# A change to a kernel

A Trainium2 kernel in Tile. Each change is traced through the code before it is run; then its result is given, and at the end why.

## The inputs

From the reference program:

~~~python
D_MODEL = 1024
BATCH = 1
SEQ = 1024
DEPTH = 1
N_META = 16
HEAD_DIM = 64
MIX_WIDTH = D_MODEL
W_A = MIX_WIDTH // 2
W_B = MIX_WIDTH - W_A
N_HEADS_A = W_A // HEAD_DIM
N_HEADS_B = W_B // HEAD_DIM
CONV_A_WIDTH = 3
CONV_B_WIDTH = 31
IN_PROJ_WIDTH = 3 * W_A + 2 * W_B
D_FF = ((8 * D_MODEL // 3 + 255) // 256) * 256
RMS_EPS = 1e-6
LN_EPS = 1e-5
kernel_name = "hybrid_shortconv_conformer_block"
_drawn_inputs = setup_inputs
def setup_inputs(seed: int = 0) -> dict:
    key = jax.random.key(seed)
    ks = jax.random.split(key, 20)
    f32 = jnp.float32
    def nrm(k, shape, scale):
        return jax.random.normal(k, shape, f32) * scale
    def gain(k, n):
        return jnp.ones((DEPTH, n), f32) + 0.05 * jax.random.normal(k, (DEPTH, n), f32)
    return {
        "x": jax.random.normal(ks[0], (BATCH, SEQ, D_MODEL), f32),
        "meta_tokens": nrm(ks[1], (N_META, D_MODEL), 1.0),
        "pre_mix_norm": gain(ks[2], D_MODEL),
        "w_in": nrm(ks[3], (DEPTH, D_MODEL, IN_PROJ_WIDTH), D_MODEL ** -0.5),
        "conv_a_w": nrm(ks[4], (DEPTH, CONV_A_WIDTH, W_A), CONV_A_WIDTH ** -0.5),
        "conv_b_w": nrm(ks[5], (DEPTH, CONV_B_WIDTH, W_B), CONV_B_WIDTH ** -0.5),
        "conv_b_bias": nrm(ks[6], (DEPTH, W_B), 0.02),
        "ln_b_gain": gain(ks[7], W_B),
        "ln_b_bias": nrm(ks[8], (DEPTH, W_B), 0.02),
        "w_out": nrm(ks[9], (DEPTH, MIX_WIDTH, D_MODEL), MIX_WIDTH ** -0.5),
        "post_mix_norm": gain(ks[10], D_MODEL),
        "pre_ffn_norm": gain(ks[11], D_MODEL),
        "w_gate": nrm(ks[12], (DEPTH, D_MODEL, D_FF), D_MODEL ** -0.5),
        "w_up": nrm(ks[13], (DEPTH, D_MODEL, D_FF), D_MODEL ** -0.5),
        "w_down": nrm(ks[14], (DEPTH, D_FF, D_MODEL), D_FF ** -0.5),
        "post_ffn_norm": gain(ks[15], D_MODEL),
    }
def setup_inputs(seed=0):
    import zlib
    import numpy as np
    out = dict(_drawn_inputs(seed))
    spreads = {}
    factors = {'conv_b_bias': 3.372, 'ln_b_bias': 6.503}
    for name, (base, spread) in spreads.items():
        noise = np.random.default_rng([zlib.crc32(name.encode()), seed]).standard_normal(out[name].shape)
        drawn = base * np.exp(spread * noise) if base else spread * noise
        out[name] = __import__('jax').numpy.asarray(drawn.astype(out[name].dtype))
    for name, factor in factors.items():
        out[name] = (out[name] * factor).astype(out[name].dtype)
    return out
~~~

## The kernel

This version passes the check below. Parts that the changes do not touch are left out, as marked.

~~~python
from contextlib import ExitStack
import concourse.bass as bass
import concourse.tile as tile
from concourse import mybir
from concourse.masks import make_identity
from concourse._compat import with_exitstack
F32 = mybir.dt.float32
F32R = mybir.dt.float32r
AF = mybir.ActivationFunctionType
ALU = mybir.AluOpType
PSUM = bass.MemoryType.PSUM
P = 128
D = 1024
SEQ = 1024
META = 16
PAD = 4
TT = PAD + META + SEQ
T3 = TT // 3
CA = 3
CB = 31
TC = SEQ + CA - 1
C3 = TC // 3
G0 = CB - 1 - META - PAD
DFF = 2816
KD = D // P
NF = DFF // P
NP = NF // 2
HALF = SEQ // 2
RMS_EPS = 1e-6
LN_EPS = 1e-5
RSCALE = -0.5
HEAD = (1, 8, 8, 8)
O_CA = 0
O_CB = O_CA + 4 * CA
O_CBB = O_CB + 4 * CB
O_LG = O_CBB + 4
O_LB = O_LG + 4
NPAR = O_LB + 4
LINE = 16
FILL = 104
NE = CB // 2 + 1
def lines(n):
    return -(-n // LINE) * LINE
@with_exitstack
def hybrid_block(ctx: ExitStack, tc: tile.TileContext, xT, x, w_first, w_in, w_out, w_gate, w_up, w_down, par, g_post, g_ffn, g_out, out):
    nc = tc.nc
    const = ctx.enter_context(tc.tile_pool(name="const", bufs=1))
    dram = ctx.enter_context(tc.tile_pool(name="dram", bufs=1, space=bass.MemoryType.DRAM))
    edge = ctx.enter_context(tc.tile_pool(name="edge", bufs=1, side="right"))
    edge.tile([P, 120], F32, name="edge")
    wp = ctx.enter_context(tc.tile_pool(name="wp", bufs=3))
    sm = ctx.enter_context(tc.tile_pool(name="sm", bufs=2))
    tp = ctx.enter_context(tc.tile_pool(name="tp", bufs=5))
    fill = ctx.enter_context(tc.tile_pool(name="fill", bufs=1))
    fill.tile([P, FILL], F32, name="fill")
    bp = ctx.enter_context(tc.tile_pool(name="bp", bufs=2))
    xs_ = ExitStack()
    xa = xs_.enter_context(tc.tile_pool(name="xa", bufs=8))
    p1 = ExitStack()
    gp = p1.enter_context(tc.tile_pool(name="gp", bufs=4))
    ct = p1.enter_context(tc.tile_pool(name="ct", bufs=2))
    fs = ExitStack()
    fp = fs.enter_context(tc.tile_pool(name="fp", bufs=1, side="right"))
    pa = ExitStack()
    aux = pa.enter_context(tc.tile_pool(name="aux", bufs=2, space=PSUM))
    px = ExitStack()
    ps1 = px.enter_context(tc.tile_pool(name="ps1", bufs=2, space=PSUM))
    order_ = ExitStack()
    order_.enter_context(tc.manual_schedule())
    ident = const.tile([P, P], F32, name="ident")
    ones = const.tile([P, P], F32R, name="ones")
    of = ones.bitcast(F32)
    nc.vector.memset(of, 1.0 / 512.0)
    pw = aux.tile([P, 512], F32, tag="a", name="warm")
    for n in (P,) * 7 + (P // 2,):
        nc.tensor.matmul(pw[:, :n], of, of[:, :n], start=True, stop=True)
    par_ = const.tile([P, lines(NPAR)], F32, name="pr")
    pr = par_[:, :NPAR]
    wsum = const.tile([P, 4, NE], F32, name="wsum")
    def big(name, dt=F32R, pool=None):
        return (pool or xg).tile([P, 4 * HALF], dt, tag="x", name=name)
    def row(pool, tag, name, n, dt=F32, **k):
        return pool.tile([P, n], dt, tag=tag, name=name, **k)
    def blocks(t):
        return t[:, : 4 * HALF].rearrange("p (a b) -> p a b", a=4)
    def mm3(o, lh, ll, rh, rl, start, stop, again=False):
        nc.tensor.matmul(o, lh, rh, start=start, stop=False, skip_group_check=again)
        nc.tensor.matmul(o, lh, rl, start=False, stop=False, skip_group_check=again)
        nc.tensor.matmul(o, ll, rh, start=False, stop=stop, skip_group_check=again)
# ... lines 90 to 92 left out
    def table(f):
        nc.scalar.activation(eps[:, 2:3], eps[:, 0:1], f)
    def rsqrt_n(ss, inv_n, e, n, name):
        v, s, t, r = (sm.tile([P, 16], F32, tag=c, name=f"{c}_{name}")[:, :n] for c in ("v", "s", "tt", "r"))
        at = eps[:, 0:1] if e == RMS_EPS else eps[:, 1:2]
        nc.scalar.activation(s, ss, AF.Abs_reciprocal_sqrt, scale=inv_n, bias=at)
        nc.vector.tensor_scalar(v, ss, inv_n, e, op0=ALU.mult, op1=ALU.add)
        nc.vector.tensor_tensor(t, s, s, op=ALU.mult)
        nc.vector.tensor_tensor(t, t, v, op=ALU.mult)
        nc.vector.scalar_tensor_tensor(r, t, 3.0, s, op0=ALU.subtract, op1=ALU.mult)
        return r
    xhb = [xa.tile([P, 2 * TT], F32R, tag="x", name=f"xh{j}").rearrange("p (a b) -> p a b", a=2) for j in range(4)]
    xlb = [xa.tile([P, 2 * TT], F32R, tag="x", name=f"xl{j}").rearrange("p (a b) -> p a b", a=2) for j in range(4)]
    xh = [xhb[k // 2][:, k % 2, :] for k in range(KD)]
    xl = [xlb[k // 2][:, k % 2, :] for k in range(KD)]
    UNITS = [(c, a) for a in range(1, 4) for c in "gv"] + [(c, a) for a in range(4) for c in "chb"]
    BASE = {"b": 0, "c": 4, "h": 8, "v": 12, "g": 16}
    raw_w, split_w = {}, {}
    def load_unit(u, cuts=(slice(0, D),)):
        ws = raw_w[u] = wp.tile([P, D], F32, tag="ws", name=f"ws_{u[0]}{u[1]}")
        for c in cuts:
            nc.sync.dma_start(ws[:, c], w_in[BASE[u[0]] + u[1]][:, c])
    def split_unit(u, eng=None):
        wh, wl = (wp.tile([P, D], F32R, tag=t, name=f"{t}_{u[0]}{u[1]}") for t in ("wh", "wl"))
        nc.scalar.copy(wh, raw_w[u])
        (eng or nc.gpsimd).tensor_tensor(wl, raw_w[u], wh.bitcast(F32), op=ALU.subtract)
        split_w[u] = [t.rearrange("p (k c) -> p k c", k=KD) for t in (wh, wl)]
    wu = {}
    def load_o(k):
        raw_w["o", k] = wp.tile([P, D], F32, tag="ws", name=f"ws_o{k}")
        nc.sync.dma_start(raw_w["o", k], w_out[k])
    def split_o(k, eng=None):
        if k in (3, 4):
            wu[k] = [held[k - 3][:, q, :] for q in range(2)]
        else:
            wu[k] = [wp.tile([P, D], F32R, tag=t, name=f"{t}_o{k}") for t in ("wh", "wl")]
        nc.scalar.copy(wu[k][0], raw_w["o", k])
        (eng or nc.vector).tensor_tensor(wu[k][1], raw_w["o", k], wu[k][0].bitcast(F32), op=ALU.subtract)
    def third(j):
        return slice(max(j * T3 - PAD, 0), (j + 1) * T3 - PAD)
    def load_x(k, cuts=(slice(None),)):
        t = row(gp, "g", f"xs{k}", G0 + TT)[:, G0 + PAD :] if k in (5, 6) else row(tp, "t", f"xs{k}", TT)[:, PAD:]
        for c in cuts:
            nc.sync.dma_start(t[:, c], xT[k][:, c])
        return t
    sa = [row(gp, "g", f"sa{j}", G0 + TT)[:, G0 + PAD :] for j in range(2)]
    def round_x(k, c=slice(None)):
        nc.scalar.activation(xh[k][:, PAD:][:, c], xs[k][:, c], AF.Copy, scale=mix[:, k : k + 1])
    def rest_x(k, c=slice(None)):
        nc.vector.scalar_tensor_tensor(xl[k][:, PAD:][:, c], xs[k][:, c], mix[:, k : k + 1], xh[k][:, PAD:][:, c].bitcast(F32), op0=ALU.mult, op1=ALU.subtract)
    def square_x(k):
        nc.scalar.activation(sa[k] if k < 2 else xs[k], xs[k], AF.Square)
    def add_x(k):
        nc.vector.tensor_tensor(sa[k % 2], sa[k % 2], xs[k], op=ALU.add)
    xs = {}
    FIRST = [("g", 0), ("v", 0), ("g", 1)]
    NU = len(FIRST) * P
    CUTS = [(0, 1), (1, 2), (2, 3), (3, 5), (5, 8)]
    raw_f = [bp.tile([P, 2 * SEQ], F32, tag="x", name=f"wf{i}") for i in range(2)]
    mix = raw_f[0][:, :KD]
    fh, fl = (fp.tile([P, KD * NU], F32R, tag=t, name=t) for t in ("fh", "fl"))
    for i, u in enumerate(FIRST):
        split_w[u] = [t.rearrange("p (k c) -> p k c", k=KD)[:, :, i * P : (i + 1) * P] for t in (fh, fl)]
    def first_raw(i):
        k0, k1 = CUTS[i]
        o = KD + k0 * NU if k0 < 5 else 0
        return raw_f[k0 // 5][:, o : o + (k1 - k0) * NU]
    def load_first(i, eng=None):
        k0, k1 = CUTS[i]
        if i:
            (eng or nc.sync).dma_start(first_raw(i), w_first[:, KD + k0 * NU : KD + k1 * NU])
        else:
            (eng or nc.sync).dma_start(raw_f[0][:, : KD + NU], w_first[:, : KD + NU])
    def split_first(i, lo=True, hi=True, eng=None):
        c = slice(CUTS[i][0] * NU, CUTS[i][1] * NU)
        if hi:
            (eng or nc.scalar.copy)(fh[:, c], first_raw(i))
        if lo:
            nc.vector.tensor_tensor(fl[:, c], first_raw(i), fh[:, c].bitcast(F32), op=ALU.subtract)
# ... lines 172 to 221 left out
    def mm_k(p, w, k, t0, n, parts):
        for j in range(parts) if isinstance(parts, int) else parts:
            ts_ = slice(t0 + j * n, t0 + (j + 1) * n)
            mm3(p[:, j, :n], w[0][:, k], w[1][:, k], xh[k][:, ts_], xl[k][:, ts_], k == 0, k == KD - 1)
    pu = {(c, 0): ps1.tile([P, 3, 512], F32, tag="p", name=f"p_{c}0") for c in "gv"}
    pg1 = aux.tile([P, 512], F32, tag="a", name="p_g1a")
    def mm_first(u, k, parts=(0, 1, 2)):
        p = pg1.rearrange("p (a b) -> p a b", a=1) if u == FIRST[2] else pu[u]
        mm_k(p, split_w[u], k, 0, T3, (0,) if u == FIRST[2] else parts)
# ... lines 231 to 243 left out
    def three(t):
        return t.rearrange("p (a b) -> p a b", a=3)
# ... lines 246 to 256 left out
    def root_x():
        ss = pu["v", 1] = ps1.tile([P, 3, 512], F32, tag="p", name="p_v1")
# ... lines 259 to 274 left out
    def gate(a):
        sg[a] = row(tp, "t", f"sg{a}", TT)
        if a == 1:
            nc.vector.tensor_tensor(sg[a][:, :T3], pg1[:, :T3], rB[:, :T3], op=ALU.mult)
        j = a == 1
        nc.vector.tensor_tensor(three(sg[a])[:, j:], pu["g", a][:, j:, :T3], rB3[:, j:], op=ALU.mult)
        nc.scalar.activation(sg[a], sg[a], AF.Sigmoid)
        nc.gpsimd.tensor_tensor(sg[a], sg[a], rB, op=ALU.mult)
    def new_g(a):
        eo = row(gp, "g", f"g{a}", G0 + TT).rearrange("p (r n) -> p r n", r=2)
        nc.gpsimd.memset(eo[:, :, : G0 // 2], 0.0)
        gpad[a] = eo[:, 0], eo[:, 1]
        return eo[:, :, G0 // 2 :]
    def value(a):
        o3 = new_g(a)
        n = T3 // 2
        for i in range(3):
            nc.vector.tensor_tensor(o3[:, :, i * n : (i + 1) * n], pu["v", a][:, i, :T3].rearrange("p (n r) -> p r n", r=2), three(sg[a])[:, i].rearrange("p (n r) -> p r n", r=2), op=ALU.mult)
    zt = [bp.tile([P, 2, SEQ], F32, tag="x", name=f"z{a}") for a in range(2)]
# ... lines 294 to 296 left out
    def halves_of(a):
        return z[a][:, :HALF], z[a][:, HALF:]
    def conv_head(a, between=None):
        if HEAD[a] > 1:
            ze, zo = halves_of(a)
            o = gpad[a][1]
            nc.scalar.activation(zo, o[:, :HALF], AF.Identity, scale=wc(a, 0), bias=pr[:, O_CBB + a : O_CBB + a + 1])
            for i in range(1, HEAD[a]):
                t = ct.tile([P, HALF], F32, tag="ct", name=f"ct{a}{i}")
                nc.scalar.activation(t, o[:, i : i + HALF], AF.Copy, scale=wc(a, i))
                nc.gpsimd.tensor_tensor(zo, zo, t, op=ALU.add)
                if between and i == 4:
                    between()
    dd = {}
    def differences(a):
        e, o = gpad[a]
        dd[a] = ct.tile([P, (G0 + TT) // 2], F32, tag="d", name=f"d{a}")
        nc.gpsimd.tensor_tensor(dd[a], e, o, op=ALU.subtract)
        nc.gpsimd.tensor_tensor(e[:, 1:], e[:, 1:], o[:, :-1], op=ALU.subtract)
    def taps(src, w, first, n, init, acc, out):
        for i in range(first, n):
            nc.vector.scalar_tensor_tensor(out if i == n - 1 else acc, src[:, i : i + HALF], w(i), init if i == first else acc, op0=ALU.mult, op1=ALU.add)
            yield
    def by_turns(*gens):
        gens = list(gens)
        while gens:
            for g in gens[:]:
                if next(g, None) is None and g.gi_frame is None:
                    gens.remove(g)
                else:
                    yield
    def conv(a):
        e, o = gpad[a]
        ze, zo = halves_of(a)
        both = aux.tile([P, 512], F32, tag="a", name=f"ac{a}")
        if HEAD[a] > 1:
            nc.scalar.copy(both, zo)
        else:
            nc.scalar.activation(both, o[:, :HALF], AF.Identity, scale=wc(a, 0), bias=pr[:, O_CBB + a : O_CBB + a + 1])
        yield from taps(o, lambda i: wc(a, i), HEAD[a], NE, both, both, both)
        ae = aux.tile([P, 512], F32, tag="a", name=f"ae{a}")
        yield from by_turns(taps(dd[a], lambda i: wb(a, 2 * i), 0, NE, both, ae, ze), taps(e[:, 1:], lambda i: wb(a, 2 * i + 1), 0, NE - 1, both, both, zo))
    def all_taps():
        for a in range(4):
            yield from conv(a)
    conv_taps = all_taps()
    def tap(n):
        for i in range(n):
            next(conv_taps, None)
    yh, yl = [None] * 8, [None] * 8
    T0 = PAD + META
    rC = r2[:, T0 - CA + 1 :]
    rS = rB[:, T0:]
    cs, cv = {}, {}
    wa = lambda a, j: pr[:, O_CA + a * CA + j : O_CA + a * CA + j + 1]
    side_of = lambda a: nc.vector if a == 3 else nc.gpsimd
    def after_c(a):
        cs[a] = row(tp, "t", f"cs{a}", TT)[:, :TC]
        nc.scalar.copy(three(cs[a]), pu["c", a][:, :, :C3])
        side_of(a).tensor_tensor(cs[a], cs[a], rC, op=ALU.mult)
    def after_h(a):
        nc.vector.tensor_tensor(three(cs[a]), pu["h", a][:, :, :C3], three(cs[a]), op=ALU.mult)
        cv[a] = row(tp, "t", f"cv{a}", TT)[:, :SEQ]
        nc.scalar.activation(cv[a], cs[a][:, 0:SEQ], AF.Copy, scale=wa(a, 0))
        for j in range(1, CA):
            u = row(tp, "t", f"u{a}{j}", TT)[:, :SEQ]
            nc.scalar.activation(u, cs[a][:, j : j + SEQ], AF.Copy, scale=wa(a, j))
            side_of(a).tensor_tensor(cv[a], cv[a], u, op=ALU.add)
        side_of(a).tensor_tensor(cv[a], cv[a], rS, op=ALU.mult)
    def after_b(a):
        yh[a], yl[a] = (yap.tile([P, SEQ], F32R, tag="y", name=f"y{c}{a}") for c in "hl")
        for q in range(2):
            s = slice(q * HALF, (q + 1) * HALF)
            nc.vector.tensor_tensor(cv[a][:, s], pu["b", a][:, q, :], cv[a][:, s], op=ALU.mult)
        nc.scalar.copy(yh[a], cv[a])
        if a < 3:
            tap(3)
            rest_y(a)
    def rest_y(a):
        nc.vector.tensor_tensor(yl[a], cv[a], yh[a].bitcast(F32), op=ALU.subtract)
    after = {"g": gate, "v": value, "c": after_c, "h": after_h, "b": after_b}
    GEO = {"g": (0, T3, 3), "v": (0, T3, 3), "c": (T0 - CA + 1, C3, 3), "h": (T0 - CA + 1, C3, 3), "b": (T0, HALF, 2)}
    LN = [(hf, a) for hf in range(2) for a in range(4)]
    hs_ = [slice(hf * HALF, (hf + 1) * HALF) for hf in range(2)]
    ln = {}
    def add_up(srcs, mids, outs):
        for q in range(3):
            for hf in range(2):
                nc.vector.tensor_tensor(outs[hf] if q == 2 else mids[hf], srcs(hf, 0) if q == 0 else mids[hf], srcs(hf, q + 1), op=ALU.add)
    def two_parts(ts, hs, ls):
        for t, h, l in zip(ts, hs, ls):
            nc.scalar.copy(h, t)
            nc.vector.tensor_tensor(l, t, h.bitcast(F32), op=ALU.subtract)
    def mean(ps, hs, ls):
        for p, h, l in zip(ps, hs, ls):
            nc.tensor.matmul(p, ones, h, start=True, stop=False)
            nc.tensor.matmul(p, ones, l, start=False, stop=True)
    def ln_sum():
        ln["zs"] = [ct.tile([P, HALF], F32, tag="ct", name=f"zs{hf}") for hf in range(2)]
        ln["sp"] = [aux.tile([P, 512], F32, tag="a", name=f"zp{hf}") for hf in range(2)]
        add_up(lambda hf, a: z[a][:, hs_[hf]], ln["sp"], ln["zs"])
        ln["zh"] = [ct.tile([P, (G0 + TT) // 2], F32R, tag="d", name=f"zh{hf}")[:, :HALF] for hf in range(2)]
        zl = row(gp, "g", "zl", G0 + TT, F32R)
        ln["zl"] = [zl[:, c] for c in hs_]
        two_parts(ln["zs"], ln["zh"], ln["zl"])
    def ln_mean():
        ln["pm"] = [aux.tile([P, 512], F32, tag="a", name=f"pm{hf}") for hf in range(2)]
# ... lines 404 to 410 left out
        ln["sp"] = [aux.tile([P, 512], F32, tag="a", name=f"qp{hf}") for hf in range(2)]
        ln["sh"], ln["sl"] = [[ct.tile([P, n], F32R, tag=t, name=f"s{c}{hf}")[:, :HALF] for hf in range(2)] for c, t, n in (("h", "d", (G0 + TT) // 2), ("l", "ct", HALF))]
        add_up(lambda hf, a: ln["sq"][hf, a], ln["sp"], [ln["sq"][hf, 0] for hf in range(2)])
        two_parts([ln["sq"][hf, 0] for hf in range(2)], ln["sh"], ln["sl"])
    def ln_var():
        ln["pv"] = [aux.tile([P, 512], F32, tag="a", name=f"pv{hf}") for hf in range(2)]
        mean(ln["pv"], ln["sh"], ln["sl"])
        for hf in range(2):
            s, s2, pv = ln["sq"][hf, 1], ln["sq"][hf, 2], ln["pv"][hf]
            nc.scalar.activation(s, pv, AF.Abs_reciprocal_sqrt, bias=eps[:, 1:2])
            nc.scalar.activation(s2, s, AF.Square)
            nc.vector.scalar_tensor_tensor(s2, pv, LN_EPS, s2, op0=ALU.add, op1=ALU.mult)
            nc.vector.scalar_tensor_tensor(pv, s2, 3.0, s, op0=ALU.subtract, op1=ALU.mult)
        table(AF.Silu)
    def ln_apply():
        for a in range(4):
            for hf in range(2):
                zz = z[a][:, hs_[hf]]
                nc.vector.scalar_tensor_tensor(zz, zz, RSCALE, ln["pv"][hf], op0=ALU.mult, op1=ALU.mult)
            nc.scalar.activation(z[a], z[a], AF.Silu, scale=pr[:, O_LG + a : O_LG + a + 1], bias=pr[:, O_LB + a : O_LB + a + 1])
    gB = {}
    def gains():
        for name, src in (("post", g_post), ("ffn", g_ffn)):
            t = row(tp, "t", f"gB_{name}", TT)[:, :D]
            nc.sync.dma_start(t, src.broadcast_to([P, D]))
            gB[name] = t
    def scale_gains():
        for t in gB.values():
            nc.scalar.mul(t, t, RSCALE)
    def start_g():
        root_x()
        nc.gpsimd.tensor_tensor(r2, rB, rB, op=ALU.mult)
        nc.vector.tensor_tensor(sg[0], sg[0], rB, op=ALU.mult)
        nc.scalar.activation(sg[0], sg[0], AF.Sigmoid)
        nc.vector.tensor_tensor(sg[0], sg[0], rB, op=ALU.mult)
        o3 = new_g(0)
        nc.vector.tensor_tensor(o3, vs.rearrange("p (n r) -> p r n", r=2), sg[0].rearrange("p (n r) -> p r n", r=2), op=ALU.mult)
        differences(0)
    def some(*fs):
        return lambda: [f() for f in fs]
    def begin(a, n, between=None):
        def f():
            differences(a)
            tap(n)
            conv_head(a, between)
        return f
    taps_ = {1: 13, 3: 14, 5: 14, 7: 16, 9: 10, 10: 16, 11: 14}
    LEAD_IN = {i: (lambda n=n: tap(n)) for i, n in taps_.items()}
    LEAD_IN.update({2: begin(1, 14), 4: begin(2, 14, lambda: split_unit(UNITS[6])), 6: some(lambda: conv_head(3), lambda: tap(14)), 8: some(lambda: differences(3), lambda: tap(14))})
    LEAD_IN.update({12: lambda: tap(40), 13: ln_sum, 16: ln_apply, 17: gains})
    AT = {(0, 2): start_g, (14, 1): ln_mean, (15, 3): ln_var}
    for i, u in enumerate(UNITS):
# ... lines 463 to 468 left out
        else:
            split_o(0, nc.gpsimd)
        if i + 2 < len(UNITS):
            load_unit(UNITS[i + 2])
        else:
            load_o(i + 2 - len(UNITS))
        if i:
            after[UNITS[i - 1][0]](UNITS[i - 1][1])
        LEAD_IN.get(i, lambda: None)()
        if u not in pu:
            pu[u] = ps1.tile([P, 3, 512], F32, tag="p", name=f"p_{u[0]}{u[1]}")
        p = pu[u]
        for k in range(KD):
            AT.get((i, k), lambda: None)()
            mm_k(p, split_w[u], k, *(GEO[u[0]] if i else (0, T3, (1, 2))))
        if i == 0:
            fs.close()
            ya = ExitStack()
            yap = ya.enter_context(tc.tile_pool(name="yap", bufs=8, side="right"))
    assert next(conv_taps, 0) == 0
    split_o(1, nc.gpsimd)
    load_o(2)
    after_b(3)
# ... lines 492 to 496 left out
    xg = ctx.enter_context(tc.tile_pool(name="xg", bufs=8, reuse_waits="tile"))
    se = ctx.enter_context(tc.tile_pool(name="se", bufs=2))
    p2 = ExitStack()
    hp = p2.enter_context(tc.tile_pool(name="hp", bufs=3))
    jp = ya.enter_context(tc.tile_pool(name="jp", bufs=2))
    banks = [ctx.enter_context(tc.tile_pool(name=f"b{i}", bufs=1, space=PSUM, reuse_waits="tile")) for i in range(8)]
    def bank(i, name):
        return banks[i].tile([P, 512], F32, tag="p", name=name)
    OUT_BANKS = [(2, 3), (7, 4), (5, 6)]
    held = [xg.tile([P, 2, D], F32R, tag="x", name=f"w_o{k}") for k in (3, 4)]
    for a in range(4):
        if a % 2 == 0:
            yb = [big(f"yb{c}{a}").rearrange("p (a b) -> p a b", a=2) for c in "hl"]
        yh[4 + a], yl[4 + a] = (t[:, a % 2, :] for t in yb)
        oh, ol = (t[4 + a].rearrange("p (n r) -> p r n", r=2) for t in (yh, yl))
        z2 = z[a].rearrange("p (r n) -> p r n", r=2)
        nc.scalar.copy(oh, z2)
# ... lines 514 to 517 left out
    hd = [dram.tile([P, D], F32, tag=f"hd{i}", name=f"hd{i}") for i in range(KD)]
    def leave_psum(i, p, s1, col):
        jk = jp.tile([P, D], F32, tag="jk", name=f"jk{i}", bufs=3)
        for q in range(2):
            d = slice(q * 512, (q + 1) * 512)
            sq = jp.tile([P, 512], F32, tag="sq", name=f"sq{i}{q}")
            nc.scalar.activation(sq, p[q], AF.Square, accum_out=s1[:, 4 * q + col : 4 * q + col + 1])
            nc.vector.tensor_tensor(jk[:, d], p[q], gB["post"][:, d], op=ALU.mult)
        return jk
    raw = {}
    def residual_x(i):
        h = hp.tile([P, D], F32, tag="h", name=f"h{i}")
        nc.sync.dma_start(h, x[i * P : (i + 1) * P, :])
        return h
    def norms(grp, left, s1, hs, between=None, first=None):
        n_ = len(grp)
        v = sm.tile([P, 16], F32, tag="s2", name=f"pm{grp[0]}")
        nc.vector.tensor_tensor(v[:, :n_], s1[:, 0:n_], s1[:, 4 : 4 + n_], op=ALU.add)
        r = rsqrt_n(v[:, :n_], 1.0 / D, RMS_EPS, n_, f"pm{grp[0]}")
        if first:
            first()
        v2 = sm.tile([P, 16], F32, tag="s2", name=f"pf{grp[0]}")
        n = {}
        for q, i in enumerate(grp):
            nc.vector.scalar_tensor_tensor(hs[i], left[i], r[:, q : q + 1], hs[i], op0=ALU.mult, op1=ALU.add)
            n[i] = row(tp, "t", f"hn{i}", TT)[:, :D]
            nc.scalar.activation(n[i], hs[i], AF.Square, accum_out=v2[:, q : q + 1])
            nc.sync.dma_start(hd[i], hs[i])
        if between:
            between()
        r = rsqrt_n(v2[:, :n_], 1.0 / D, RMS_EPS, n_, f"pf{grp[0]}")
        for q, i in enumerate(grp):
            nc.vector.scalar_tensor_tensor(n[i], hs[i], r[:, q : q + 1], gB["ffn"], op0=ALU.mult, op1=ALU.mult)
        return n
    def turn(i, n, at=(0, 1)):
        c = slice((i % 4) * P, (i % 4 + 1) * P)
        for q in range(2):
            pt = bank(at[q], f"pt{i}_{q}")
            for k in range(4):
                nc.tensor.transpose(pt[:, k * P : (k + 1) * P], n[:, (4 * q + k) * P : (4 * q + k + 1) * P], ident)
            p4 = pt.rearrange("p (a b) -> p a b", a=4)
            nc.scalar.copy(raw[q, i // 4][:, :, c], p4)
            if (q, i // 4) == (0, 0):
                nc.scalar.copy(B11[0][:, :, c], p4)
                nc.vector.tensor_tensor(B11[1][:, :, c], p4, B11[0][:, :, c].bitcast(F32), op=ALU.subtract)
    xd = {i: dram.tile([P, D], F32, tag=f"xd{i}", name=f"xd{i}") for i in range(3)}
    def send(i, n, t):
        nc.vector.transpose(t.rearrange("p (j k q) -> p j k q", j=4, k=8), n.rearrange("p (k j q) -> p j k q", k=8, j=4))
        nc.sync.dma_start(xd[i], t)
    def fetch(i, n):
        for j in range(4):
            src = xd[i].rearrange("(i r) (j x) -> j r i x", i=4, j=4)[j]
            nc.sync.dma_start(n[32 * j : 32 * j + 32].rearrange("r (i x) -> r i x", i=4), src)
    def receive(i, n):
        c = slice(i * P, (i + 1) * P)
        split4 = lambda t: t[:, :, c].rearrange("p k (i q) -> p k i q", i=4)
        for q in range(2):
            n4 = n.rearrange("p (i k q) -> p k i q", i=4, k=8)[:, 4 * q : 4 * q + 4]
            if q == 0:
                nc.scalar.copy(split4(B11[0]), n4)
                nc.vector.tensor_tensor(split4(B11[1]), n4, split4(B11[0]).bitcast(F32), op=ALU.subtract)
            nc.scalar.copy(split4(raw[q, 0]), n4)
    st = None
    free = [5, 6, 7, 4, 0, 1, 2, 3]
    def piece(name):
        return st.tile([P, 512], F32, tag="s", name=name)
    def add(o, a, b, eng=None):
        (eng or nc.vector).tensor_tensor(o, a, b, op=ALU.add)
    def sub(o, a, b, eng=None):
        (eng or nc.vector).tensor_tensor(o, a, b, op=ALU.subtract)
    def mul(o, a, b, eng=None):
        (eng or nc.vector).tensor_tensor(o, a, b, op=ALU.mult)
    n_ops = [0]
    def operand_hi(src, name, place=None):
        pool, tag = place or (wp, ("wh", "wl")[n_ops[0] % 2])
        t = pool.tile([P, 2, 512], F32R, tag=tag, name=f"op_{name}", bufs=3)
        if not place:
            n_ops[0] += 1
        nc.scalar.copy(t[:, 0, :], src)
        return t
    def halves(f, o, a, b):
        for h in range(2):
            s = slice(2 * h, 2 * h + 2)
            f(o[:, s, :], a[:, s, :], b[:, s, :])
    names = ("A11", "A12", "A22", "S1", "S2", "S3", "S4")
    gd = {n: [dram.tile([P, 2, 512], F32R, tag=f"gd{n}_{j}", name=f"gd{n}_{j}") for j in range(NP)] for n in names}
    class Pair:
        def __init__(self, j):
            self.j, self.u, self.pb, self.at, self.v = j, {}, {}, {}, {}
            if j > 2:
                for i in range(2):
                    self.load(i)
        def load(self, i, ms=(0, 1)):
            j = self.j
            for m, src in [(m, (w_gate, w_up)[m]) for m in ms]:
                if i == 1 or ((m, j % 2) == (0, 0) if j > 1 else (m, j) == (1, 1)):
                    t = row(tp, "t", f"u{j}{m}{i}", TT)[:, :D]
                else:
                    t = wp.tile([P, D], F32, tag="ws", name=f"u{j}{m}{i}")
                nc.sync.dma_start(t, src[i * NP + j])
                self.u[m, i] = t
        def a_side(self, n, m):
            a11, a12 = self.u[m, 0][:, :512], self.u[m, 0][:, 512:]
            if n not in (1, 2):
                a21, a22 = self.u[m, 1][:, :512], self.u[m, 1][:, 512:]
            if n == 1:
                s = a11
            elif n == 6:
                add(a21, a21, a22)
                sub(a11, a21, a11)
                s = a11
            elif n == 2:
                s = a12
            elif n == 5:
                s = a21
            elif n == 7:
                sub(a21, a22, a11)
                s = a21
            elif n == 3:
                sub(a12, a12, a11)
                s = a12
            else:
                s = a22
            return s
        def product(self, n, ops):
            where = {1: "x1", 2: "x1", 6: "y1", 5: "y2", 7: "x2", 4: "x2", 3: "y3"}[n]
            for m in range(2):
                if n not in (2, 4):
                    self.at[where, m] = free.pop(0)
                    self.pb[where, m] = bank(self.at[where, m], f"{where}{self.j}{m}")
                p = self.pb[where, m]
                ks = [slice(k * P, (k + 1) * P) for k in range(4)]
                if n == 6 and self.j == 0:
                    for q, (l, r) in enumerate(((0, 0), (1, 0), (0, 1))):
                        for k in range(4):
                            nc.tensor.matmul(p, ops[m][:, l, ks[k]], X[n][r][:, k, :], start=q == 0 and k == 0, stop=q == 2 and k == 3)
                    continue
                for k in range(4):
                    mm3(p, ops[m][:, 0, ks[k]], ops[m][:, 1, ks[k]], X[n][0][:, k, :], X[n][1][:, k, :], n not in (2, 4) and k == 0, k == 3, n in (2, 4))
            def left():
                for m in range(2):
                    self.leave(n, m, self.pb[where, m])
                    if n not in (1, 7):
                        free.append(self.at[where, m])
            return left
        def leave(self, n, m, p):
            v, j = self.v, self.j
            if n == 1:
                v["U2", m] = piece(f"U2{j}{m}") if j % 2 else se.tile([P, 512], F32, tag="s", name=f"U2{j}{m}")
# ... lines 667 to 669 left out
            elif n == 2:
# ... lines 671 to 673 left out
                else:
                    mul(v["G11"], p, v["G11"])
            elif n == 5:
                v["U4", m] = piece(f"U4{j}{m}")
                add(v["U4", m], p, v["U2", m])
            elif n == 7:
                v["C22", m] = piece(f"C22{j}{m}")
# ... lines 681 to 685 left out
            else:
                add(v["U2", m], p, v["U2", m])
                self.glu("U2", m)
                if m == 1 and 1 < j < NP - 1:
                    self.sums(nc.gpsimd)
        def glu(self, c, m):
            v = self.v
            if m == 0:
                nc.scalar.activation(v[c, 0], v[c, 0], AF.Silu)
            else:
                mul(v[c, 0], v[c, 0], v[c, 1], None if (self.j, c) == (NP - 1, "U2") else nc.gpsimd)
        def split(self, *names):
            for name in names:
                t, o = self.v.pop(name), gd[name][self.j]
                hi = HI[0][:, n_hi[0] % 4, :]
                n_hi[0] += 1
                nc.scalar.copy(hi, t)
                sub(t.bitcast(F32R), t, hi.bitcast(F32))
                nc.sync.dma_start(o[:, 0, :].bitcast(F32), hi.bitcast(F32))
                nc.sync.dma_start(o[:, 1, :].bitcast(F32), t)
        def sums(self, eng=None):
            v = self.v
            v["A11"], v["A12"], v["S3"], v["A22"] = v["G11"], v["U2", 0], v["U4", 0], v["C22", 0]
            v["S1"] = piece(f"GS1{self.j}")
            add(v["S1"], v["S3"], v["A22"], eng)
            sub(v["S3"], v["A11"], v["S3"], eng)
            v["S2"] = piece(f"GS2{self.j}")
            sub(v["S2"], v["S1"], v["A11"], eng)
            v["S4"] = piece(f"GS4{self.j}")
            sub(v["S4"], v["A12"], v["S2"], eng)
            for k in [k for k in v if k not in names]:
                del v[k]
    def group(grp, ks, at):
        pm = {i: [bank(b, f"po{i}{q}") for q, b in enumerate(OUT_BANKS[j])] for j, i in enumerate(grp)}
        def mm(i, k):
            c = slice(i * P, (i + 1) * P)
            for q in range(2):
                d = slice(q * 512, (q + 1) * 512)
                mm3(pm[i][q], yh[k][:, c], yl[k][:, c], wu[k][0][:, d], wu[k][1][:, d], k == ks[0], k == ks[-1])
        for s, k in enumerate(ks[:-2]):
            at.get(s, lambda: None)()
            for i in grp:
                mm(i, k)
        at.get(6, lambda: None)()
        for i in grp:
            for k in ks[-2:]:
                mm(i, k)
        s1 = sm.tile([P, 16], F32, tag="s1", name=f"s1_{grp[0]}")
        return s1, {i: leave_psum(i, pm[i], s1, q) for q, i in enumerate(grp)}
    def ahead(k=None, n=None):
        def f():
            if k is not None:
                split_o(k)
            if n is not None:
                load_o(n)
        return f
    up, middle = list(range(KD)), [5, 6, 7, 3, 4, 0, 1, 2]
    load_o(4)
    hs = {i: residual_x(i) for i in (0, 1, 2)}
    pairs = {j: Pair(j) for j in range(3)}
    s1, left = group((0, 1, 2), up, {0: ahead(3, 5), 1: ahead(4, 6), 2: lambda: [ahead(5, 7)(), scale_gains(), table(AF.Abs_reciprocal_sqrt)], 3: ahead(6, 0), 4: ahead(7, 1), 6: ahead(None, 2)})
    B11 = [blocks(big(f"B11{j}", pool=bp)) for j in "hl"]
    for q in range(2):
        raw[q, 0] = blocks(big(f"raw{q}0", F32))
    hn = norms((0, 1, 2), left, s1, hs)
    for i in range(3):
        send(i, hn[i], left[i])
    for i in range(3):
        fetch(i, hn[i])
    def turns(*grp, at=(0, 1)):
        return lambda: [turn(i, hn.pop(i), at if q else (0, 1)) for q, i in enumerate(grp)]
    def back(i):
        return lambda: receive(i, hn.pop(i))
    hs = {i: residual_x(i) for i in (3, 4, 5)}
    s1, left = group((3, 4, 5), middle, {1: ahead(0, 5), 2: ahead(1, 6), 3: lambda: [ahead(2, 7)(), back(0)()], 4: back(1), 5: back(2)})
    hn = norms((3, 4, 5), left, s1, hs)
    n_hi = [0]
    X = {1: B11}
    def t1_sum(i):
        c = slice(i * P, (i + 1) * P)
        r11, r12 = raw[0, 0], raw[0, 1]
        sub(r11[:, :, c], r12[:, :, c], r11[:, :, c])
    def t2_sum(i):
        c = slice(i * P, (i + 1) * P)
        sub(T2r[:, :, c], r22[:, :, c], r11[:, :, c])
    def t2_hi(i):
        c = slice(i * P, (i + 1) * P)
        nc.scalar.copy(X[6][0][:, :, c], T2r[:, :, c])
    def t2_lo(i):
        c = slice(i * P, (i + 1) * P)
        sub(X[6][1][:, :, c], T2r[:, :, c], X[6][0][:, :, c].bitcast(F32))
    def split_lo(o, src):
        for h in range(2):
            s = slice(2 * h, 2 * h + 2)
            sub(o[1][:, s, :], src[:, s, :], o[0][:, s, :].bitcast(F32))
    def pair(name, pools):
        return [blocks(big(f"{name}{j}", pool=p)) for j, p in zip("hl", pools)]
    def copy_hi(o, src):
        for h in range(2):
            s = slice(2 * h, 2 * h + 2)
            nc.scalar.copy(o[0][:, s, :], src[:, s, :])
    order = [(j, n) for n in (1, 2, 6, 5, 7, 3, 4) for j in range(2)]
    order += [(j, n) for j in range(2, NP) for n in (1, 6, 2, 5, 7, 3, 4)]
    made, sums = {}, {}
    LEAD = 2
    def a_side(s, *places):
        if s >= len(order) or s in made:
            return
        j, n = order[s]
        if j > 1 and n == 1 and j + 1 < NP:
            pairs[j + 1] = Pair(j + 1)
        src = sums.pop(s, None) or [pairs[j].a_side(n, m) for m in range(2)]
        t = [operand_hi(src[m], f"{n}_{j}{m}", places[m] if places else None) for m in range(2)]
        for m in range(2):
            sub(t[m][:, 1, :], src[m], t[m][:, 0, :].bitcast(F32))
        made[s] = t
    def pairs_load():
        split_o(7)
        pairs[1].load(0, (0,))
    def early():
        for q in range(2):
            raw[q, 1] = blocks(big(f"raw{q}1", F32))
        turns(4, 5, at=(5, 6))()
        pairs[1].load(0, (1,))
        for i in range(2):
            t1_sum(i)
        a_side(0)
        a_side(1, (hp, "h"), (jp, "jk"))
    hs = {i: residual_x(i) for i in (6, 7)}
    s1, left = group((6, 7), up, {1: ahead(5), 2: lambda: [split_o(6), pairs[0].load(0)], 3: pairs_load, 5: turns(3), 6: early})
    r11, r21, r12, r22 = raw[0, 0], raw[1, 0], raw[0, 1], raw[1, 1]
    X[2] = pair("B21", (None, None))
    T2r = blocks(big("T2r", F32))
    results = {s: pairs[order[s][0]].product(order[s][1], made.pop(s)) for s in range(2)}
    def between():
        pairs[0].load(1)
        results[0]()
        split_lo(X[2], r21)
        a_side(2)
    hn = norms((6, 7), left, s1, hs, between, lambda: copy_hi(X[2], r21))
    del left, hs
    table(AF.Silu)
    ya.close()
    p2.close()
    rp = ctx.enter_context(tc.tile_pool(name="rp", bufs=5, side="right", reuse_waits="tile"))
    st = ctx.enter_context(tc.tile_pool(name="st", bufs=11, reuse_waits="tile"))
    X[6] = pair("T2", (rp, rp))
    a_side(3)
    for f in (t2_sum, t2_hi, t2_lo):
        for i in range(2):
            f(i)
    def t1():
        X[5] = pair("T1", (None, rp))
        copy_hi(X[5], r11)
        split_lo(X[5], r11)
    def t3():
        halves(sub, r12, r22, r12)
        X[7] = pair("T3", (rp, None))
        T4.append(blocks(big("T4l")))
        copy_hi(X[7], r12)
        split_lo(X[7], r12)
    def b22():
        T4.append(blocks(big("T4h")))
        X[3] = pair("B22", (rp, None))
        copy_hi(X[3], r22)
        split_lo(X[3], r22)
    def t4():
        l, h = T4
        X[4] = h, l
        halves(sub, r21, r21, T2r)
        copy_hi(X[4], r21)
        split_lo(X[4], r21)
        HI.append(blocks(big("HI")))
    HI, T4 = [], []
    WB = {}
    last_gain = []
    def load_b(b, g):
        n_ = min(4, NP - 4 * g)
        pool = {(0, 0): bp, (0, 1): bp, (0, 2): rp, (1, 0): rp, (2, 1): rp, (2, 2): rp, (3, 1): rp}.get((b, g))
        t = WB[b, g] = blocks(big(f"wb{b}{g}", F32, pool))
        src = w_down[4 * g : 4 * g + n_, :, b // 2, b % 2 * 512 : (b % 2 + 1) * 512]
        for k in range(n_) if b == 0 else (slice(0, n_),):
            nc.sync.dma_start(t[:, k, :], src[k]) if b == 0 else nc.scalar.dma_start(t[:, k, :], src.rearrange("j p c -> p j c"))
    def load_pair(j, i):
        return lambda: pairs[j].load(i)
# ... lines 871 to 875 left out
    def load(n, an, j, tag):
        if (n, j) not in loads:
            if n == 4 and j >= NP - 2:
                if not late_a:
                    late_a.append(blocks(big("a4")))
                k = 2 * (j - NP + 2)
                loads[n, j] = late_a[0][:, k : k + 2, :]
            else:
                loads[n, j] = wp.tile([P, 2, 512], F32R, tag=tag, name=f"a{n}_{j}")
            nc.gpsimd.dma_start(loads[n, j], gd[an][j])
    for s, (j, n) in enumerate(order):
        if s < 2:
            continue
        done = pairs[j].product(n, made.pop(s))
        if s == 2:
            results.pop(1)()
            turns(6, 7, at=(2, 3))()
            sums[4] = [pairs[0].a_side(6, m) for m in range(2)]
        if s == len(order) - 1:
            load(1, "A11", 2, "ws")
            load(1, "A11", 3, "wh")
        results.pop(s - 1, lambda: None)()
        if s == 2:
            for f in (t1_sum, t2_sum):
                for i in range(2, 4):
                    f(i)
            a_side(4)
            for f in (t2_hi, t2_lo):
                for i in range(2, 4):
                    f(i)
        if s == len(order) - 3:
            for q in range(2):
                load(1, "A11", q, "ws")
        for f in extra.get(s, ()):
            f()
        a_side(s + LEAD)
        if s in (13, 16):
            pairs[s == 16].sums()
        if s in first_splits:
            pairs[first_splits[s][0]].split(*first_splits[s][1:])
        elif j > 2:
            pairs[j - 1].split(*later_splits.get(n, ()))
        if (j, n) == (NP - 1, 2):
            last_gain.append(row(tp, "t", "gB_out", TT)[:, :D])
            nc.scalar.dma_start(last_gain[0], g_out.broadcast_to([P, D]))
        if j == NP - 1:
            for b, g in {6: ((0, 0), (0, 1)), 2: ((0, 2),), 5: ((1, 0),), 7: ((1, 1),)}.get(n, ()):
                load_b(b, g)
        results[s] = last = done
# ... lines 925 to 927 left out
    hold = {}
    def keep(n, pool):
        if n not in hold:
            hold[n] = blocks(big(n, F32, pool))
        return hold[n]
    free += [i for i in range(8) if i not in free]
    QX = [bank(free[i], f"qx{i}") for i in range(4)]
    QY = [bank(free[4 + i], f"qy{i}") for i in range(4)]
    ssq = [[sm.tile([P, 16], F32, tag="sp", name=f"sp{t}{dh}", bufs=4) for dh in range(2)] for t in range(2)]
    def squares(i, dh, src):
        jk = piece(f"jo{i}{dh}")
        nc.scalar.activation(jk, src, AF.Square, accum_out=ssq[i // 4][dh][:, i % 4 : i % 4 + 1])
    hr = {}
    def residual(ti):
        hr[ti] = row(tp, "t", f"hr{ti}", TT)[:, :D]
        (nc.scalar if ti < 4 else nc.sync).dma_start(hr[ti], hd[ti])
    def scale(ti, r, y, q):
        dq = slice(q * 512, (q + 1) * 512)
        nc.vector.scalar_tensor_tensor(y, y, r, hr[ti][:, dq], op0=ALU.mult, op1=ALU.add)
        nc.sync.dma_start(out[ti * P : (ti + 1) * P, dq], y)
    def use_b(b, g):
        for j in range(4 * g, min(4 * g + 4, NP)):
            wd[j][b] = WB[b, g][:, j % 4, :]
    work, made = [], {}
    later_b = {3: (1, 2), 12: (2, 0), 14: (2, 1), 16: (2, 2), 19: (3, 0), 21: (3, 1), 23: (3, 2)}
    def down(n, an, bside, banks, begin, leave, held=2):
        for j in range(NP - held):
            work.append([n, j, an, bside, [(banks[i], i, j, begin and j == 0, False, not begin, None) for i in range(4)]])
        for j in range(NP - held, NP - 1):
            work.append([n, j, an, bside, []])
        work.append([n, NP - 1, an, bside, [(banks[i], i, j, False, j == NP - 1, not begin, leave) for i in range(4) for j in range(NP - held, NP)]])
    AHEAD = 4
    def load_step(s):
        if s < len(work):
            n, j, an = work[s][:3]
            load(n, an, j, ("ws", "wh")[s // 3 % 2])
    ready = {}
    def bsum(s):
        if s < len(work):
            ready[s] = work[s][3](work[s][1])
    def sides(s):
        bsum(s + 1)
        if s < len(work):
            n, j = work[s][:2]
            b = ready.pop(s)
            if (n, j) not in made:
                side(n, j, b)
    def side(n, j, b):
        if n == 4 and j >= NP - 6:
            k = j - NP + 6
            if k % 2 == 0:
                late_b.append(blocks(big(f"db{n}_{j}", pool=(bp, bp, rp)[k // 2])))
            t = late_b[-1][:, k % 2 * 2 : k % 2 * 2 + 2, :]
        else:
            t = wp.tile([P, 2, 512], F32R, tag="wl", name=f"db{n}_{j}")
        nc.scalar.copy(t[:, 0, :], b)
        sub(t[:, 1, :], b, t[:, 0, :].bitcast(F32))
        made[n, j] = t
    late_b = []
    def run():
        bsum(0)
        for s in range(LEAD):
            sides(s)
        todo = []
        for s, (n, j_, _, _, mms) in enumerate(work):
            for bank_, i, j, b, e, again, leave in mms:
                c = slice(i * P, (i + 1) * P)
                oa, ob = loads[n, j], made[n, j]
                mm3(bank_, oa[:, 0, c], oa[:, 1, c], ob[:, 0, :], ob[:, 1, :], b, e, again)
                if e and leave:
                    todo.append(lambda f=leave, i=i, b=bank_: f(i, b))
            load_step(s + AHEAD)
            if s in later_b:
# ... lines 1001 to 1033 left out
    after = []
    def in_place(f, o, a, b):
        def made(j):
            f(wd[j][o], wd[j][a], wd[j][b])
            return wd[j][o]
        return made
    def leave5(i, p):
        nc.scalar.copy(keep("E5", None)[:, i, :], p)
    def leave1(i, p):
        nc.scalar.copy(keep("E1", None)[:, i, :], p)
    def leave2(i, p):
        squares(i, 0, p)
        mul(keep("D11", None)[:, i, :], p, g0)
    def leave6(i, p):
        E1, E5 = hold["E1"], hold["E5"]
        add(E1[:, i, :], p, E1[:, i, :])
        sub(E5[:, i, :], E1[:, i, :], E5[:, i, :])
    def leave7(i, p):
        t = keep("D22", None)[:, i, :]
        add(t, p, hold["E1"][:, i, :])
        add(p, p, hold["E5"][:, i, :])
        squares(4 + i, 1, t)
        return lambda: mul(t, t, g1)
    def finish3():
        tot = sm.tile([P, 16], F32, tag="tot", name="tot0")
        add(tot[:, :4], ssq[0][0][:, :4], ssq[0][1][:, :4])
        r = rsqrt_n(tot[:, :4], 1.0 / D, RMS_EPS, 4, "out0")
        def one(ti):
            for q, t in enumerate(("D11", "E1")):
                scale(ti, r[:, ti : ti + 1], hold[t][:, ti, :], q)
            residual(4 + ti)
        after.extend([lambda ti=ti: one(ti) for ti in range(4)])
    def leave3(i, p):
        t = hold["E1"][:, i, :]
        add(t, p, t)
        squares(i, 1, t)
        if i == 3:
            after.append(finish3)
        return lambda: mul(t, t, g1)
    def finish4(rest):
        for f in rest:
            f()
        known = sm.tile([P, 16], F32, tag="tot", name="known")
        nc.vector.tensor_scalar(known[:, :4], ssq[1][1][:, :4], 1.0 / D, RMS_EPS, op0=ALU.mult, op1=ALU.add)
        for i in range(4):
            p, y, c = QX[i], hold["E5"][:, i, :], slice(i, i + 1)
            squares(4 + i, 0, p)
            v, s, t, r = (sm.tile([P, 16], F32, tag=n, name=f"{n}_out{4 + i}")[:, :1] for n in ("v", "s", "tt", "r"))
# ... lines 1082 to 1101 left out
_OUT = (1, SEQ, D)
def kernel(**inputs):
# ... lines 1104 to 1107 left out
    def cols(v, n):
        v = v.reshape(-1, n, P)
        return np.transpose(v, (2, 1, 0)).reshape(P, -1)
# ... lines 1111 to 1122 left out
    def units(w, n):
        return w.reshape(KD, P, n, P).transpose(2, 1, 0, 3).reshape(n, P, D)
    w_in_u = units(a["w_in"][0], 20)
    first = np.stack([w_in_u[u].reshape(P, KD, P) for u in (16, 12, 17)], axis=2).reshape(P, -1)
# ... lines 1127 to 1142 left out
    args = [nc.dram_tensor(k, v.shape, mybir.dt.from_np(v.dtype), kind="ExternalInput").ap() for k, v in arrays.items()]
    args.append(nc.dram_tensor("out", (SEQ, D), F32, kind="ExternalOutput").ap())
# ... lines 1145 to 1149 left out
~~~

## The check

Each version is built for the chip and then run in the instruction-level simulator with its race detector on. The run must end, and the outputs must be finite and agree with the reference within bounds. A version can fail by a data race, a semaphore race, a deadlock, NaN or inf, wrong values, a read of memory that it has not written, or a refusal by the build. The simulator fills memory that was never written with NaN and refuses most reads of bytes that still belong to an earlier tile. Tile gives a tile its slot at its first write; tiles of one tag take their slots in the order in which the code first writes them, while other ready work may be reordered; a deadlock over slots is found when the kernel is built. The race detector takes semaphore waits and drains, with what follows from them, as order. Queue order serves between TensorE's matmuls and transposes, except in the row-tile case below; on another engine it does not order a compute instruction's write after an earlier compute instruction's read, whatever the distance. It also counts as data races, when nothing orders them, two engines on one PSUM bank and 32-partition quadrant, reads included; two matmuls from different row tiles of one tiling mode into one bank and quadrant; and two Pool instructions in which different Q7 cores both read or both write the same 16 partitions, the cores being counted from each operand's start partition. A wait on an engine's compute instruction covers its earlier compute instructions. Most reads of SBUF or PSUM bytes last written under another tensor's name are refused, padding included.

## Change 1, to the kernel above

~~~diff
--- before.py
+++ after.py
@@ -364,7 +364,8 @@
             side_of(a).tensor_tensor(cv[a], cv[a], u, op=ALU.add)
         side_of(a).tensor_tensor(cv[a], cv[a], rS, op=ALU.mult)
     def after_b(a):
-        yh[a], yl[a] = (yap.tile([P, SEQ], F32R, tag="y", name=f"y{c}{a}") for c in "hl")
+        y = big(f"y{a}", pool=rp)
+        yh[a], yl[a] = y[:, :SEQ], y[:, SEQ:]
         for q in range(2):
             s = slice(q * HALF, (q + 1) * HALF)
             nc.vector.tensor_tensor(cv[a][:, s], pu["b", a][:, q, :], cv[a][:, s], op=ALU.mult)
@@ -484,7 +485,7 @@
         if i == 0:
             fs.close()
             ya = ExitStack()
-            yap = ya.enter_context(tc.tile_pool(name="yap", bufs=8, side="right"))
+            rp = ctx.enter_context(tc.tile_pool(name="rp", bufs=4, side="right", reuse_waits="tile"))
     assert next(conv_taps, 0) == 0
     split_o(1, nc.gpsimd)
     load_o(2)
@@ -529,13 +530,11 @@
         h = hp.tile([P, D], F32, tag="h", name=f"h{i}")
         nc.sync.dma_start(h, x[i * P : (i + 1) * P, :])
         return h
-    def norms(grp, left, s1, hs, between=None, first=None):
+    def norms(grp, left, s1, hs, between=None):
         n_ = len(grp)
         v = sm.tile([P, 16], F32, tag="s2", name=f"pm{grp[0]}")
         nc.vector.tensor_tensor(v[:, :n_], s1[:, 0:n_], s1[:, 4 : 4 + n_], op=ALU.add)
         r = rsqrt_n(v[:, :n_], 1.0 / D, RMS_EPS, n_, f"pm{grp[0]}")
-        if first:
-            first()
         v2 = sm.tile([P, 16], F32, tag="s2", name=f"pf{grp[0]}")
         n = {}
         for q, i in enumerate(grp):
@@ -693,7 +692,7 @@
             if m == 0:
                 nc.scalar.activation(v[c, 0], v[c, 0], AF.Silu)
             else:
-                mul(v[c, 0], v[c, 0], v[c, 1], None if (self.j, c) == (NP - 1, "U2") else nc.gpsimd)
+                mul(v[c, 0], v[c, 0], v[c, 1], None if self.j < 2 or (self.j, c) == (NP - 1, "U2") else nc.gpsimd)
         def split(self, *names):
             for name in names:
                 t, o = self.v.pop(name), gd[name][self.j]
@@ -786,19 +785,23 @@
             nc.scalar.copy(o[0][:, s, :], src[:, s, :])
     order = [(j, n) for n in (1, 2, 6, 5, 7, 3, 4) for j in range(2)]
     order += [(j, n) for j in range(2, NP) for n in (1, 6, 2, 5, 7, 3, 4)]
-    made, sums = {}, {}
+    made, high, sums = {}, {}, {}
     LEAD = 2
-    def a_side(s, *places):
+    def a_high(s, *places):
         if s >= len(order) or s in made:
             return
         j, n = order[s]
         if j > 1 and n == 1 and j + 1 < NP:
             pairs[j + 1] = Pair(j + 1)
         src = sums.pop(s, None) or [pairs[j].a_side(n, m) for m in range(2)]
-        t = [operand_hi(src[m], f"{n}_{j}{m}", places[m] if places else None) for m in range(2)]
-        for m in range(2):
-            sub(t[m][:, 1, :], src[m], t[m][:, 0, :].bitcast(F32))
-        made[s] = t
+        made[s] = [operand_hi(src[m], f"{n}_{j}{m}", places[m] if places else None) for m in range(2)]
+        high[s] = src
+    def a_low(s):
+        for m, src in enumerate(high.pop(s, ())):
+            sub(made[s][m][:, 1, :], src, made[s][m][:, 0, :].bitcast(F32))
+    def a_side(s, *places):
+        a_high(s, *places)
+        a_low(s)
     def pairs_load():
         split_o(7)
         pairs[1].load(0, (0,))
@@ -807,29 +810,30 @@
             raw[q, 1] = blocks(big(f"raw{q}1", F32))
         turns(4, 5, at=(5, 6))()
         pairs[1].load(0, (1,))
+        a_side(0)
+        a_side(1, (hp, "h"), (jp, "jk"))
+        X[2] = pair("B21", (rp, rp))
+        copy_hi(X[2], raw[1, 0])
+        split_lo(X[2], raw[1, 0])
         for i in range(2):
             t1_sum(i)
-        a_side(0)
-        a_side(1, (hp, "h"), (jp, "jk"))
     hs = {i: residual_x(i) for i in (6, 7)}
     s1, left = group((6, 7), up, {1: ahead(5), 2: lambda: [split_o(6), pairs[0].load(0)], 3: pairs_load, 5: turns(3), 6: early})
     r11, r21, r12, r22 = raw[0, 0], raw[1, 0], raw[0, 1], raw[1, 1]
-    X[2] = pair("B21", (None, None))
     T2r = blocks(big("T2r", F32))
     results = {s: pairs[order[s][0]].product(order[s][1], made.pop(s)) for s in range(2)}
     def between():
         pairs[0].load(1)
         results[0]()
-        split_lo(X[2], r21)
         a_side(2)
-    hn = norms((6, 7), left, s1, hs, between, lambda: copy_hi(X[2], r21))
+    hn = norms((6, 7), left, s1, hs, between)
     del left, hs
     table(AF.Silu)
     ya.close()
     p2.close()
-    rp = ctx.enter_context(tc.tile_pool(name="rp", bufs=5, side="right", reuse_waits="tile"))
+    rq = ctx.enter_context(tc.tile_pool(name="rq", bufs=1, side="right", reuse_waits="tile"))
     st = ctx.enter_context(tc.tile_pool(name="st", bufs=11, reuse_waits="tile"))
-    X[6] = pair("T2", (rp, rp))
+    X[6] = pair("T2", (None, None))
     a_side(3)
     for f in (t2_sum, t2_hi, t2_lo):
         for i in range(2):
@@ -861,7 +865,7 @@
     last_gain = []
     def load_b(b, g):
         n_ = min(4, NP - 4 * g)
-        pool = {(0, 0): bp, (0, 1): bp, (0, 2): rp, (1, 0): rp, (2, 1): rp, (2, 2): rp, (3, 1): rp}.get((b, g))
+        pool = {(0, 0): bp, (0, 1): bp, (0, 2): rp, (1, 0): rq, (2, 1): rp, (2, 2): rp, (3, 1): rp}.get((b, g))
         t = WB[b, g] = blocks(big(f"wb{b}{g}", F32, pool))
         src = w_down[4 * g : 4 * g + n_, :, b // 2, b % 2 * 512 : (b % 2 + 1) * 512]
         for k in range(n_) if b == 0 else (slice(0, n_),):
@@ -894,6 +898,8 @@
         if s == len(order) - 1:
             load(1, "A11", 2, "ws")
             load(1, "A11", 3, "wh")
+        if s > 2:
+            a_high(s + LEAD)
         results.pop(s - 1, lambda: None)()
         if s == 2:
             for f in (t1_sum, t2_sum):
@@ -908,7 +914,7 @@
                 load(1, "A11", q, "ws")
         for f in extra.get(s, ()):
             f()
-        a_side(s + LEAD)
+        a_low(s + LEAD)
         if s in (13, 16):
             pairs[s == 16].sums()
         if s in first_splits:
@@ -976,7 +982,7 @@
         if n == 4 and j >= NP - 6:
             k = j - NP + 6
             if k % 2 == 0:
-                late_b.append(blocks(big(f"db{n}_{j}", pool=(bp, bp, rp)[k // 2])))
+                late_b.append(blocks(big(f"db{n}_{j}", pool=(bp, bp, rq)[k // 2])))
             t = late_b[-1][:, k % 2 * 2 : k % 2 * 2 + 2, :]
         else:
             t = wp.tile([P, 2, 512], F32R, tag="wl", name=f"db{n}_{j}")
~~~

### Trace

1. The diff, hunk by hunk.
 - `after_b`: two `yap` tiles per a become one `big(f"y{a}", pool=rp)` tile, tag "x", halves for yh and yl.
 - Pool after unit 0: `yap` (8 x 4 KiB, closed with `ya`) becomes `rp`, bufs=4, right side, held by `ctx`.
 - `norms`: the `first` hook goes.
 - `glu`: pairs 0 and 1 multiply on VectorE.
 - `a_side` splits into `a_high` (source, high part) and `a_low` (low part).
 - `early`: `X[2]` is made there in (rp, rp), from `raw[1, 0]`; `t1_sum` moves after it.
 - After the last group: `X[2]` in xg and its split in `between` go; the late five-slot `rp` becomes `rq`, bufs=1; `X[6]` moves from (rp, rp) to (None, None).
 - `load_b`: (1, 0) moves to `rq`.
 - Product loop: `a_high` before `results.pop(s - 1)`, `a_low` at the old place.
 - `side`: the third late tile moves to `rq`.

2. `after_b` shapes. `big` gives [128, 4*512] = 2048 F32R columns; `y[:, :SEQ]` and `y[:, SEQ:]` are 1024 each. `nc.scalar.copy(yh[a], cv[a])` writes the first half, `rest_y` the second. Both are written under the same name that TensorE later reads. `pool or xg` does not evaluate `xg` while the pool is truthy. `rp` is bound at i == 0, before the first "b" unit's `after`. Closes.

3. Space and stack order. 8 x 4 KiB equals 4 x 8 KiB. Later 4 + 1 slots of 8 KiB equal the former five. `ya` now holds only `jp`, opened after `hp`, and `ya.close()` precedes `p2.close()`, so the left side closes last-in first-out. Closes.

4. `glu` on VectorE for j < 2: `v[c, 0]` and `v[c, 1]` are SBUF pieces or `se` tiles of 512 columns, all 128 partitions. Two SBUF inputs in one start quadrant, a legal operand set. Closes.

5. `early` and `X[2]`. Does the (rp, rp) pair overwrite y tiles still wanted? The last group runs `up` = 0..7; `ks[:-2]` issues k = 0..5, and `at.get(6)` comes after these, before k = 6, 7. Tiles y0..y3 are read at k = 0..3, so all their matmuls stand earlier in the code. B21h and B21l can take the slots of y0 and y1, with waits on those matmuls. `raw[1, 0]` has columns 0..2 from `receive` and column 3 from `turns(3)` at position 5. The source is complete. Closes.

6. `a_high` / `a_low`. For s = 2 the plain `a_side(4)` still runs, and `a_low(4)` pops an empty tuple. For s = 3, `a_high(5)` needs `pairs[1].u[m, 1]`, loaded by an entry of `extra` whose lines are left out; whether that entry is at 2 or 3 cannot be seen. Operand tags wh and wl have bufs=3 and take one tile each per step: s, s+1, s+2. The slot of s-1 is released by product s-1, already issued. For (j, 1), `Pair(j + 1)` needs 5 "t" and 3 "ws" slots for pairs j and j+1; the last read of pair j-1, n = 4, was in the previous trip's `a_low`. At the last trips `a_high` returns and `a_low` pops nothing. No slot cycle from this move in the printed lines.

7. Slots of `rp`, tag "x", four. The question is how many tiles are live at once. First writes in code order:
 - y0, y1, y2, y3: released after k = 3 of group (6, 7).
 - B21h, B21l: `X[2] = pair("B21", (rp, rp))`.
 - T1l: `X[5] = pair("T1", (None, rp))`.
 - T3h: `X[7] = pair("T3", (rp, None))`.
 - B22h: `X[3] = pair("B22", (rp, None))`, a line the diff does not touch.
 
 After the y tiles, B21h, B21l, T1l and T3h fill four slots. B22h is a fifth. Before the change the five were T2h, T2l, T1l, T3h, B22h in bufs=5, with B21 in xg.

8. Could one of the first four be released before B22h is wanted? Order begins (0,1), (1,1), (0,2), (1,2), (0,6), (1,6), (0,5), (1,5), (0,7), (1,7), (0,3), so n = 3 is first used at s = 10. `product` reads `X[n][0]` and `X[n][1]` for every j, and `order += [(j, n) for j in range(2, NP) for n in (1, 6, 2, 5, 7, 3, 4)]` continues to j = 10. A middle trip, j = 5, reads X[2] at n = 2, X[5] at n = 5, X[7] at n = 7. The last reads are (10, 2), (10, 5), (10, 7), all far after s = 10. No entry of X is rebuilt, so the same tiles serve all eleven pairs.

9. Does the extra pool help? `rq` holds one slot and is used only by `load_b` (1, 0) and the late "db" tile. `b22` names `rp`. The left-out lines with `extra` decide only when `b22` is called; it must be called for X[3] to exist, before product (0, 3). The order of T1, T3 and B22 does not matter either: all three plus B21 are needed by s = 10, five tiles in four slots.

10. The cycle. The ScalarE copy `copy_hi(X[3], r22)` first writes B22h and waits for a release in `rp`. If B21h is the slot taken, that release waits for the matmuls of (10, 2); T1l or T3h give (10, 5) or (10, 7). These stand on TensorE after product (0, 3), which reads B22h. If another of the five were the one left out, its product would wait likewise. Nothing on any schedule breaks this, since TensorE issues the products in program order.

11. Other places. xg exchanges B21 for T2: raw x 4, T2r, T2h, T2l, T1h make eight, the former count with B21. Closes. `load_b` on `rq` and the late tile follow each other in one slot with waits; they come after the cycle anyway.

12. Weighing. The unseen timing of `extra` in step 6 is only a possibility. The five live tiles in four `rp` slots are certain and depend on printed lines alone. A wait over slots that never ends is the forecast, found when the kernel is built.

Verdict before the run: it deadlocks (chance of passing: 4 in 100).

### Result

The version deadlocked.

~~~text
DeadlockException: Deadlock detected!
Tile u200_3524 (needed by I-3525, InstDMACopy from kernel.py::616) is waiting for a slot of tag 't' of pool 'tp' (bufs=5); all of that tag's slots are held by u001_3124, u011_3126, u101_3242, u110_2990, u111_3244.
Tile B22h_3478 (needed by I-3480, InstTensorCopy from kernel.py::785) is waiting for a slot of tag 'x' of pool 'rp' (bufs=4); all of that tag's slots are held by B21h_3004, B21l_3005, T1l_3317, T3h_3394.
If the tiles on a line above must be live at the same time, raise bufs= for their tag or give some of them another tag.
  line 1151, in kernel: with tile.TileContext(nc, schedule_with_timeline_sim=True) as tc:
~~~

## Trying a fix

Steps 7 to 10 found this fault: the message's `rp` line has `B22h` waiting behind `B21h`, `B21l`, `T1l` and `T3h` at bufs=4. The `tp` line's u200 is likely secondary. `T1l` belongs in idle `rq`: (10, 5) frees it before `load_b(1, 0)`.

~~~diff
--- before.py
+++ after.py
@@ -840,5 +840,5 @@
             f(i)
     def t1():
-        X[5] = pair("T1", (None, rp))
+        X[5] = pair("T1", (None, rq))
         copy_hi(X[5], r11)
         split_lo(X[5], r11)
~~~

`rp` then holds exactly B21h, B21l, T3h and B22h. `rq` holds T1l, then wb10, whose load stands after product (10, 5), then the late db tile. Space is unchanged, since `rq` already has its slot. The remaining risks are the `tp` line, if its wait is not only a consequence of the blocked ScalarE copy, and left-out lines that may use `rp` or time the `extra` calls. Passing is more likely than not. Chance of passing: 77 in 100.

The patched version passed the check.

The pass confirms that moving `T1l` to `rq` ends both waits, the `tp` one with its code untouched; the patched version was not run on a chip. The patch cures the fault and keeps the whole change. It gives up the empty slot for `load_b(1, 0)`, which now waits for the matmuls of (10, 5). `B22h` in `rq` is another place, untried, where that load would wait for (10, 3).

## Why change 1 failed

A tile takes its slot at its first write and waits while all slots of its tag are held; the check's description and the message give this rule. Before the change, the same `X[3] = pair("B22", (rp, None))` was safe because `rp` had `bufs=5` for T2h, T2l, T1l, T3h and B22h, with B21 in `xg`.

On a chip. The build stops while the instructions are being ordered, so no program exists and nothing reaches a chip.

The trace in hindsight. Steps 7, 8 and 10 decided it and hold.

Step 6 left open when the `extra` lines load `pairs[1].u[m, 1]`. The message lists those tiles among the holders of `tp`, and the patched version passes with that code unchanged, so the doubt closes. Step 9 left the calling time of `b22` open, rightly as irrelevant. The trace did not foresee the message's `tp` line.

To carry over. When a pool loses slots or gains tiles, count for each tag, including allocations the diff leaves untouched, the tiles whose last uses can come only after a further tile of that tag is first written. If they fill `bufs`, that write never gets a slot.
